# A change to a kernel

A Trainium2 kernel in Tile. Each change is traced through the code before it is run; then its result is given, and at the end why.

## The inputs

From the reference program:

~~~python
D_MODEL = 1024
BATCH = 1
SEQ = 1024
DEPTH = 2
MEM_LEN = 256
N_EVEN = (DEPTH + 1) // 2
N_ODD = DEPTH // 2
EPS = 1e-6
A_HEADS = 4
A_WIDTH = D_MODEL // 2
HEAD_DIM = A_WIDTH // A_HEADS
IDX_HEADS = 16
IDX_DIM = 64
TOPK_MAX = 256
Q_BLOCK = 128
ROPE_THETA = 500000.0
POOL_WINDOWS = (2, 4, 8, 16)
B_WIDTH = D_MODEL - A_WIDTH
POOL_GROUP = B_WIDTH // len(POOL_WINDOWS)
AB_SIZES = (A_WIDTH, A_WIDTH, A_WIDTH, B_WIDTH, IDX_HEADS * IDX_DIM, IDX_HEADS, IDX_DIM)
IN_AB = sum(AB_SIZES)
AB_SPLITS = [int(s) for s in np.cumsum(AB_SIZES)[:-1]]
D_CONV = D_MODEL
CONV_WIDTH = 31
C_HEADS = 4
C_HEAD_DIM = D_MODEL // C_HEADS
D_FF = -(-8 * D_MODEL // (3 * 256)) * 256
kernel_name = 'hybrid_dsa_pool_conformer_trunk'
_drawn_inputs = setup_inputs
def setup_inputs(seed: int = 0) -> dict:
    key = jax.random.key(seed)
    ks = iter(jax.random.split(key, 40))
    def dense(shape, fan_in):
        return jax.random.normal(next(ks), shape, jnp.float32) * fan_in ** -0.5
    def gain(shape):
        return 1.0 + 0.05 * jax.random.normal(next(ks), shape, jnp.float32)
    def bias(shape):
        return 0.02 * jax.random.normal(next(ks), shape, jnp.float32)
    return {
        'x': jax.random.normal(next(ks), (BATCH, SEQ, D_MODEL), jnp.float32),
        'mem': jax.random.normal(next(ks), (BATCH, MEM_LEN, D_MODEL), jnp.float32),
        'norm_mix': gain((DEPTH, D_MODEL)),
        'norm_cross': gain((DEPTH, D_MODEL)),
        'norm_mem': gain((DEPTH, D_MODEL)),
        'norm_ffn': gain((DEPTH, D_MODEL)),
        'w_in_ab': dense((N_EVEN, D_MODEL, IN_AB), D_MODEL),
        'a_q_norm': gain((N_EVEN, HEAD_DIM)),
        'a_k_norm': gain((N_EVEN, HEAD_DIM)),
        'pool_w': dense((N_EVEN, len(POOL_WINDOWS), POOL_GROUP, POOL_GROUP), POOL_GROUP),
        'pool_scale': gain((N_EVEN, B_WIDTH)),
        'w_out_ab': dense((N_EVEN, D_MODEL, D_MODEL), D_MODEL),
        'conv_w_in': dense((N_ODD, D_MODEL, 2 * D_CONV), D_MODEL),
        'conv_b_in': bias((N_ODD, 2 * D_CONV)),
        'conv_dw_w': dense((N_ODD, CONV_WIDTH, D_CONV), CONV_WIDTH),
        'conv_dw_b': bias((N_ODD, D_CONV)),
        'conv_ln_g': gain((N_ODD, D_CONV)),
        'conv_ln_b': bias((N_ODD, D_CONV)),
        'conv_w_out': dense((N_ODD, D_CONV, D_MODEL), D_CONV),
        'cross_wq': dense((DEPTH, D_MODEL, D_MODEL), D_MODEL),
        'cross_wk': dense((DEPTH, D_MODEL, D_MODEL), D_MODEL),
        'cross_wv': dense((DEPTH, D_MODEL, D_MODEL), D_MODEL),
        'cross_q_norm': gain((DEPTH, C_HEAD_DIM)),
        'cross_k_norm': gain((DEPTH, C_HEAD_DIM)),
        'cross_wo': dense((DEPTH, D_MODEL, D_MODEL), D_MODEL),
        'ffn_w_gate': dense((DEPTH, D_MODEL, D_FF), D_MODEL),
        'ffn_w_up': dense((DEPTH, D_MODEL, D_FF), D_MODEL),
        'ffn_w_down': dense((DEPTH, D_FF, D_MODEL), D_FF),
    }
def setup_inputs(seed=0):
    import zlib
    import numpy as np
    out = dict(_drawn_inputs(seed))
    spreads = {}
    factors = {'norm_cross': 8.0,
     'norm_mem': 5.986,
     'a_q_norm': 8.0,
     'a_k_norm': 8.0,
     'conv_b_in': 5.572,
     'conv_dw_b': 3.254,
     'conv_ln_b': 6.386,
     'cross_q_norm': 8.0,
     'cross_k_norm': 8.0}
    for name, (base, spread) in spreads.items():
        noise = np.random.default_rng([zlib.crc32(name.encode()), seed]).standard_normal(out[name].shape)
        drawn = base * np.exp(spread * noise) if base else spread * noise
        out[name] = __import__('jax').numpy.asarray(drawn.astype(out[name].dtype))
    for name, factor in factors.items():
        out[name] = (out[name] * factor).astype(out[name].dtype)
    return out
~~~

## The kernel

This version passes the check below. Parts that the changes do not touch are left out, as marked.

~~~python
import math
from contextlib import ExitStack, contextmanager
import numpy as np
import concourse.bass as bass
import concourse.tile as tile
from concourse import mybir
from concourse.masks import make_identity
from concourse._compat import with_exitstack
F32 = mybir.dt.float32
F32R = mybir.dt.float32r
U32 = mybir.dt.uint32
I32 = mybir.dt.int32
AF = mybir.ActivationFunctionType
ALU = mybir.AluOpType
AX = mybir.AxisListType
P = 128
T = 1024
D = 1024
NK = D // P
HALF = 512
EPS = 1e-6
TOPK = 256
FILL = -3.4028234663852886e38
NEG = -1.0e37
NF = 22
MEM = 256
TAPS = 31
WINDOWS = (2, 4, 8, 16)
V_MIX, V_CROSS, V_MEM, V_FFN = 0, 16, 32, 48
V_AQ, V_AK, V_PS = 64, 65, 66
V_CB, V_DW, V_DB, V_LG, V_LB = 70, 86, 86 + 248, 342, 350
V_CQ, V_CK = 358, 362
NV = 366
@with_exitstack
def trunk_kernel(ctx: ExitStack, tc: tile.TileContext, io, dbg=None):
    nc = tc.nc
    uid = [0]
    def nm(s):
        uid[0] += 1
        return f"{s}_{uid[0]}"
    def pool(stack, name, **kw):
        return stack.enter_context(tc.tile_pool(name=name, bufs=1, reuse_waits="tile", **kw))
    PSUM = bass.MemoryType.PSUM
    cpool = ctx.enter_context(tc.tile_pool(name="const", bufs=1))
    com = pool(ctx, "common")
    dpool = ctx.enter_context(tc.tile_pool(name="spill", bufs=1, space=bass.MemoryType.DRAM))
    ps = pool(ctx, "ps", space=PSUM)
    def A(shape=(P, 1024), dt=F32, name="a"):
        return com.tile(list(shape), dt, tag="A", bufs=24, name=nm(name))
    def H(tag, shape=(P, 512), dt=F32):
        return com.tile(list(shape), dt, tag=tag, bufs={"sq": 3, "acc": 2, "xt": 3}[tag], name=nm(tag))
    def tiny(n=4, dt=F32, name="t"):
        return cpool.tile([P, 8], dt, tag="tiny", bufs=32, name=nm(name))[:, :n]
    def G(shape=(P, 512), name="g"):
        return ps.tile(list(shape), F32, tag="G", bufs=3, name=nm(name))
    def B(shape=(P, 512), name="b"):
        return ps.tile(list(shape), F32, tag="B", bufs=1, name=nm(name))
    def tap(name, ap):
        if dbg is not None and name in dbg:
            nc.sync.dma_start(dbg[name], ap)
    vecs = cpool.tile([P, NV], F32, name="vecs")
    nc.sync.dma_start(vecs, io["vecs"])
    ident = cpool.tile([P, P], F32, name="ident")
    make_identity(nc, ident)
    ones = cpool.tile([P, 1], F32, name="ones")
    nc.vector.memset(ones, 1.0)
    neghalf = cpool.tile([P, 8], F32, name="neghalf")
    nc.vector.memset(neghalf, -0.5)
    def vcol(c):
        return vecs[:, c:c + 1]
    def hs(half):
        return slice(half * HALF, (half + 1) * HALF)
    def tk(t):
        return slice(t * P, (t + 1) * P)
    def split(hi, lo, src, lo_eng=None):
        nc.scalar.activation(hi, src, AF.Copy)
        (lo_eng or nc.vector).tensor_tensor(lo, src, hi.bitcast(F32), op=ALU.subtract)
    class Stream:
        def __init__(self, alloc, ahead):
            self.src, self.alloc, self.ahead, self.made, self.at = [], alloc, ahead, [], 0
        def add(self, src, shape=(NK, P), eng=None):
            self.src.append((src, shape, eng))
        def _make(self):
            src, shape, eng = self.src[len(self.made)]
            n = shape[0] * shape[1]
            raw = com.tile([P] + list(shape), F32, tag="raw", bufs=2, name=nm("raw"))
            nc.sync.dma_start(raw, src)
            w = self.alloc(n)
            hi, lo = (w[:, i].rearrange("p (a b) -> p a b", b=shape[1]) for i in range(2))
            split(hi, lo, raw, eng)
            self.made.append((hi, lo))
        def prefetch(self, n):
            while len(self.made) < min(len(self.src), self.at + n):
                self._make()
        def next(self):
            self.prefetch(1 + self.ahead)
            w = self.made[self.at]
            self.made[self.at] = None
            self.at += 1
            return w
    W = Stream(lambda n: com.tile([P, 2, n], F32R, tag="w", bufs=4, name=nm("w")), 2)
    PL = nc.gpsimd
    def add_kv(l, eng):
        for m in range(NK):
            W.add(io["wk"][l, m], eng=eng)
        for n in range(2):
            for kp in range(4):
                W.add(io["wv"][l, n, kp], (2, HALF), eng)
    add_kv(0, PL)
    W.add(io["w_ikw"], (NK, 80), PL)
    for m in range(16):
        W.add(io["w0"][m], eng=PL)
    for kp in range(4):
        W.add(io["w0v"][kp], (2, HALF), PL)
    for g in range(4):
        W.add(io["w0"][16 + g], eng=PL)
    def add_ffn(l, chunks):
        for f in chunks:
            W.add(io["w_gate"][l, f])
            W.add(io["w_up"][l, f])
    def add_each(w):
        for m in range(w.shape[0]):
            W.add(w[m])
    def add_cross(l):
        for w in ("wq", "wq", "wo", "wo"):
            add_each(io[w][l])
    TAIL = [(f, f + 1) for f in range(18, NF, 2)]
    add_each(io["w_out"])
    add_cross(0)
    add_ffn(0, range(NF))
    add_ffn(0, TAIL[0])
    add_each(io["conv_in"])
    add_ffn(0, range(TAIL[1][0], NF))
    add_kv(1, None)
    add_each(io["conv_in"])
    add_each(io["conv_out"])
    add_each(io["wq"][1])
    add_each(io["conv_out"])
    for w in ("wq", "wo", "wo"):
        add_each(io[w][1])
    add_ffn(1, range(NF))
    def mm3(out, lhs, rhs, first, last):
        (lh, ll), (rh, rl) = lhs, rhs
        nc.tensor.matmul(out, lh, rh, start=first, stop=False)
        nc.tensor.matmul(out, lh, rl, start=False, stop=False)
        nc.tensor.matmul(out, ll, rh, start=False, stop=last)
    def gemm_tile(out, w, xs, half, order=range(NK), cut=slice(None)):
        hi, lo = w
        for n, k in enumerate(order):
            xh, xl = xs(k, half)
            mm3(out, (hi[:, k], lo[:, k]), (xh[:, cut], xl[:, cut]), n == 0, n == NK - 1)
    def rstd_of(ss, n, inv, post=None):
        ms, rs = tiny(n, name="ms"), tiny(n, name="rs")
        nc.vector.tensor_scalar(ms, ss, inv, EPS, op0=ALU.mult, op1=ALU.add)
        nc.gpsimd.tensor_tensor(rs, ms, neghalf[:, :n], op=ALU.pow)
        if post is not None:
            nc.vector.tensor_scalar_mul(rs, rs, post)
        return rs
    def token_sums(out, src, n):
        for t in range(n // P):
            nc.tensor.matmul(out[:, t:t + 1], src[:, tk(t)], ones, start=True, stop=True)
    def broadcast(out, rs, cols):
        for i, c in enumerate(cols):
            nc.tensor.matmul(out[:, tk(i)], rs[:, c:c + 1].to_broadcast([P, P]), ident, start=True, stop=True)
    def sum_squares(src, n):
        acc = H("acc")
        for k in range(NK):
            d = acc if k == 0 else H("sq")
            nc.scalar.activation(d[:, :n], src(k), AF.Square)
            if k:
                nc.vector.tensor_tensor(acc[:, :n], acc[:, :n], d[:, :n], op=ALU.add)
        return acc
    def rms(src, n, gcol, dst):
        acc = sum_squares(src, n)
        nt = n // P
# ... lines 176 to 180 left out
        for k in range(NK):
            t = H("xt")
            nc.vector.scalar_tensor_tensor(t[:, :n], src(k), vcol(gcol + k), bc[:, :n], op0=ALU.mult, op1=ALU.mult)
            hi, lo = dst(k)
            split(hi, lo, t[:, :n])
    def pairs(name):
        made = {}
        def get(k, half):
            if (k, half) not in made:
                made[k, half] = A((P, 2, HALF), F32R, name)
            t = made[k, half]
            return t[:, 0], t[:, 1]
        return get
    def normer(h, gcol, name):
        xn = pairs(name)
        return xn, lambda half: rms(lambda k: h(k, half), HALF, gcol, lambda k: xn(k, half))
    def ordered(tile_of, after=None):
        ws = {}
        for lo in (0, 4):
            for half in range(2):
                for m in range(lo, lo + 4):
                    if m not in ws:
                        ws[m] = W.next()
                    tile_of(m, half, ws[m])
                    if half:
                        del ws[m]
                if lo and after:
                    after(half)
    def load_mem(new):
        mem = [new((P, 4, MEM), F32, "mem") for _ in range(2)]
        for i in range(2):
            nc.sync.dma_start(mem[i], io["memT"][:, 4 * i:4 * i + 4])
        return mem
    def norm_mem(l, mem, new):
        mh = [new((P, 4, MEM), F32R, "mh") for _ in range(2)]
        ml = [new((P, 4, MEM), F32R, "ml") for _ in range(2)]
        rms(lambda k: mem[k // 4][:, k % 4], MEM, V_MEM + 8 * l,
            lambda k: (mh[k // 4][:, k % 4], ml[k // 4][:, k % 4]))
        return mh, ml
    def cross_k(l, mhl, kT):
        mh, ml = mhl
        for hd in range(4):
            acc = H("acc")
            for j in range(2):
                m = 2 * hd + j
                w = W.next()
                p = G(name="pk")
                for k in range(NK):
# ... lines 229 to 239 left out
            for j in range(2):
                m = 2 * hd + j
                nc.vector.tensor_tensor(kT[m // 4][:, m % 4], kT[m // 4][:, m % 4], bc[:, :MEM], op=ALU.mult)
    def cross_v(l, mhl, v):
        mh, ml = mhl
        for n in range(2):
            pv = [G(name="pv") for _ in range(2)]
            for kp in range(4):
                w = W.next()
                for kk in range(2):
                    k = 2 * kp + kk
# ... lines 251 to 255 left out
    def mixer0(right):
        st = ExitStack()
        psx = pool(st, "psx0", space=PSUM)
        def X(name="px"):
            return psx.tile([P, 1024], F32, tag="X", bufs=2, name=nm(name))
        p0 = ExitStack()
        mp = pool(p0, "mem0")
        def M(shape, dt, name):
            return mp.tile(list(shape), dt, name=nm(name))
        mem = load_mem(M)
        W.prefetch(1)
        xt = [A(name="x") for _ in range(NK)]
        for half in range(2):
            for k in range(NK):
                nc.sync.dma_start(xt[k][:, hs(half)], io["xT"][:, k, hs(half)])
        xn, norm = normer(lambda k, half: xt[k][:, hs(half)], V_MIX, "xn")
        mhl = norm_mem(0, mem, M)
        norm(0)
        kvd = [dpool.tile([P, T], F32, name=f"kvd{i}") for i in range(4)]
        kv = [M((P, 4, MEM), F32, "kT") for _ in range(2)] + [M((P, T), F32, "cv") for _ in range(2)]
        cross_k(0, mhl, kv[:2])
        norm(1)
        cross_v(0, mhl, kv[2:])
        for i in range(4):
            nc.sync.dma_start(kvd[i], kv[i].rearrange("p a b -> p (a b)") if i < 2 else kv[i])
# ... lines 281 to 284 left out
        ciq, siq = (ikp.tile([P, T], F32, name=n) for n in ("ciq", "siq"))
        ikh, ikl = (ikp.tile([P, T], F32R, name=n) for n in ("ikh", "ikl"))
        swap8 = [(i + 8) % 16 if i < 16 else i for i in range(32)]
        swap16 = [(i + 16) % 32 for i in range(32)]
        wk = W.next()
        ikr = A(name="ikr")
        for half in range(2):
            p = G(name="pik")
            gemm_tile(p[:80], wk, xn, half)
            nc.scalar.activation(ikr[:80, hs(half)], p[:80], AF.Copy)
        nc.sync.dma_start(ciq, io["rope_i"][0])
        nc.sync.dma_start(siq, io["rope_i"][1])
        def iq_gemm(m):
            w = W.next()
            pa, pb = G(name="pia"), G(name="pib")
            gemm_tile(pa[:, :256], w, xn, 0, cut=slice(256, 512))
            gemm_tile(pb, w, xn, 1)
            iq = A((P, T - TOPK), name="iq")
            nc.scalar.activation(iq[:, :256], pa[:, :256], AF.Copy)
            nc.scalar.activation(iq[:, 256:], pb, AF.Copy)
            return iq
        iqs = iq_gemm(0)
        iw = cpool.tile([P, 8, 16], F32, name="iw")
# ... lines 308 to 321 left out
        QI = T - TOPK
        lo64, hi64 = slice(0, 64), slice(64, 128)
        sc = {i: scp.tile([P, (i + 1) * P], F32, name=f"sc{i}") for i in range(2, 8)}
        for m in range(8):
# ... lines 326 to 337 left out
            for i in range(2, 8):
                nk = (i + 1) * P
                for j, own in enumerate((lo64, hi64)):
# ... lines 341 to 346 left out
                    r = ikp.tile([P, nk], F32, tag="r", bufs=3, name=nm("r"))
# ... lines 348 to 359 left out
        BATCH = ((5, 6, 7), (2, 3, 4))
        keyp = pool(st, "keys")
        junk = [keyp.tile([P, T], U16, name=f"junk{i}") for i in range(2)]
        key = {i: keyp.tile([P, (i + 1) * P], U16, name=f"key{i}") for i in range(2, 8)}
# ... lines 364 to 367 left out
        def top_k(bt):
            n = len(bt)
            def col(dt, name):
                return cpool.tile([P, n], dt, name=nm(name))
            cnt, cand, flip, low, sgn, off = (col(d, nme) for d, nme in (
                (F32, "cnt"), (U32, "cand"), (U32, "flip"), (F32, "low"), (F32, "sgn"), (F32, "off")))
            def count(data, scalar, out=cnt):
                for b, i in enumerate(bt):
                    turn[0] ^= 1
                    nc.vector.tensor_scalar(junk[turn[0]][:, :(i + 1) * P], data(i), scalar(b), None, op0=ALU.is_ge,
                                            op1=ALU.add, accum_out=out[:, b:b + 1])
            def at(t):
                return lambda b: t[:, b:b + 1].bitcast(F32)
            def upper(i):
                return key[i].bitcast(BF16)
            count(upper, lambda b: 0.0)
            nc.vector.tensor_scalar(flip.bitcast(I32), cnt, float(TOPK), -1.0, op0=ALU.is_lt, op1=ALU.mult)
            nc.vector.tensor_scalar(cand, flip, 1 << 30, None, op0=ALU.bitwise_xor)
            for bit in range(30, 15, -1):
                count(upper, at(cand))
# ... lines 388 to 390 left out
                else:
                    nc.vector.tensor_tensor(cand, flip, cand, op=ALU.bitwise_xor)
            nc.vector.tensor_scalar(flip, cand, 1, None, op0=ALU.bitwise_and)
            nc.vector.tensor_scalar(sgn, flip, -2.0, 1.0, op0=ALU.mult, op1=ALU.add)
            nc.vector.tensor_scalar(off, flip, 65535.0, None, op0=ALU.mult)
            nc.vector.tensor_scalar(cand, cand, 0xFFFF0000, None, op0=ALU.bitwise_and)
            for b, i in enumerate(bt):
                nk = (i + 1) * P
# ... lines 399 to 406 left out
            for bit in range(15, -1, -1):
                count(lambda i: key[i], at(low))
                nc.vector.tensor_scalar(flip.bitcast(F32), cnt, float(TOPK), -float(1 << bit), op0=ALU.is_lt, op1=ALU.mult)
                if bit:
# ... lines 411 to 415 left out
            nc.vector.tensor_tensor(cand, cand, flip, op=ALU.bitwise_or)
            count(lambda i: sc[i], at(cand))
            return {i: (at(cand)(b), cnt[:, b:b + 1]) for b, i in enumerate(bt)}
        p2 = ExitStack()
        pp = pool(p2, "proj")
        cqk, sqk = (pp.tile([32, T], F32, name=n) for n in ("cqk", "sqk"))
        nc.sync.dma_start(cqk, io["rope_q"][0])
        nc.sync.dma_start(sqk, io["rope_q"][1])
        poolw = pp.tile([P, 4, P], F32, name="poolw")
        nc.sync.dma_start(poolw, io["pool_w"])
        poolrc = pp.tile([P, 4, 16], F32, name="poolrc")
        nc.sync.dma_start(poolrc, io["pool_rc"])
        rsq = cpool.tile([P, 8, 4], F32, name="rsq")
        qd = dpool.tile([P, 8, 4, P], F32, name="qd")
        bd = [dpool.tile([P, T], F32, name=f"bd{h}") for h in range(4)]
        def ptile(name):
            return pp.tile([P, T], F32, tag="t", bufs=3, name=nm(name))
        def rope(t):
            for half in range(2):
                sh = H("xt")[:32]
                th = t[:32, hs(half)]
                nc.vector.stream_shuffle(sh, th, swap16)
                nc.gpsimd.tensor_tensor(th, th, cqk[:, hs(half)], op=ALU.mult)
                nc.gpsimd.tensor_tensor(sh, sh, sqk[:, hs(half)], op=ALU.mult)
                nc.vector.tensor_tensor(th, th, sh, op=ALU.add)
        kT = []
        for which in range(2):
            for hd in range(4):
                w = W.next()
                t = ptile("qk") if which else A(name="k")
                rss = []
                for half in range(2):
                    p = G(name="pqk")
                    if True:
                        gemm_tile(p, w, xn, half)
                    nc.scalar.activation(t[:, hs(half)], p, AF.Copy, scale=vcol(V_AQ if which else V_AK))
                    sq = H("sq")
                    nc.scalar.activation(sq, p, AF.Square)
                    ss = B(name="ss")
                    token_sums(ss, sq, HALF)
                    rss.append(rstd_of(ss[:, :4], 4, 1.0 / P, post=P ** -0.5 if which else None))
                    if which:
                        nc.vector.tensor_copy(rsq[:, 4 * half:4 * half + 4, hd], rss[-1])
# ... lines 459 to 462 left out
                else:
# ... lines 464 to 468 left out
                    tap(f"k{hd}", t)
        wv = [W.next() for kp in range(4)]
        v = [A((P, 2, HALF), name="v") for _ in range(4)]
        for kt in range(8):
            p = G(name="pv")
            for k in range(NK):
                xh, xl = xn(k, kt // 4)
                mm3(p, (xh[:, tk(kt % 4)], xl[:, tk(kt % 4)]), (wv[k // 2][0][:, k % 2], wv[k // 2][1][:, k % 2]),
                    k == 0, k == NK - 1)
            nc.scalar.activation(v[kt // 2][:, kt % 2], p, AF.Copy)
        for g in range(4):
            w = W.next()
            u = ptile("qk")
            for half in range(2):
                p = G(name="pu")
                gemm_tile(p, w, xn, half)
                nc.scalar.activation(u[:, hs(half)], p, AF.Copy)
            cur, s = u, 1
# ... lines 487 to 503 left out
        p4 = ExitStack()
        ap = pool(p4, "attend")
        diag = cpool.tile([P, P], F32, name="diag")
        nc.gpsimd.memset(diag, 0.0)
        nc.gpsimd.affine_select(diag, diag, pattern=[[-1, P]], compare_op=ALU.is_ge, fill=NEG, base=0, channel_multiplier=1)
        oa = [[(A((P, 2, HALF), F32R, "oh"), A((P, 2, HALF), F32R, "ol")) for _ in range(2)] for _ in range(2)]
        def attend(i, bias):
            nk = (i + 1) * P
            qb = ap.tile([P, 4, P], F32, tag="qb", bufs=3, name=nm("qb"))
            nc.sync.dma_start(qb, qd[:, i])
            mx, nb, sm, rc = (tiny(4, name=n) for n in ("mx", "nb", "sm", "rc"))
            po = B((P, 4, P), name="po")
            for hd in range(4):
                p = X("pl")
                for c in range(0, nk, 512):
                    n = min(512, nk - c)
                    nc.tensor.matmul(p[:, c:c + n], qb[:, hd], kT[hd][:, c:c + n], start=True, stop=True)
                l = ap.tile([P, nk], F32, tag="L", bufs=4, name=nm("L"))
                if i == 0 or i == 1:
                    if i:
                        nc.vector.tensor_copy(l[:, :P], p[:, :P])
                    nc.vector.tensor_tensor(l[:, tk(i)], p[:, tk(i)], diag, op=ALU.add)
                    nc.vector.tensor_reduce(mx[:, hd:hd + 1], l, axis=AX.X, op=ALU.max)
                else:
                    nc.vector.tensor_tensor_reduce(out=l, in0=p[:, :nk], in1=bias, op0=ALU.add, op1=ALU.max, scale=1.0,
                                                   scalar=FILL, accum_out=mx[:, hd:hd + 1])
                c1 = slice(hd, hd + 1)
                nc.vector.scalar_tensor_tensor(nb[:, c1], mx[:, c1], -1.0, rsq[:, i, c1], op0=ALU.mult, op1=ALU.mult)
                nc.scalar.activation(l, l, AF.Exp, scale=rsq[:, i, c1], bias=nb[:, c1], accum_out=sm[:, c1])
                nc.vector.reciprocal(rc[:, c1], sm[:, c1])
                nc.gpsimd.tensor_scalar(l, l, rc[:, c1], 1.0, op0=ALU.mult, op1=ALU.mult)
                for k0 in range(0, i + 1, 4):
                    n = min(4, i + 1 - k0)
                    pt = G((P, 4, P), name="pt")
                    for kt in range(n):
                        nc.tensor.transpose(pt[:, kt], l[:, tk(k0 + kt)], ident)
                    pT = H("xt", (P, 4, P))
                    nc.scalar.activation(pT[:, :n], pt[:, :n], AF.Copy)
                    for kt in range(n):
                        kk = k0 + kt
                        nc.tensor.matmul(po[:, hd], v[kk // 2][:, kk % 2, tk(hd)], pT[:, kt], start=kk == 0, stop=kk == i)
            half, c = i // 4, tk(i % 4)
            for hp in range(2):
                oh, ol = oa[half][hp]
                split(oh[:, :, c], ol[:, :, c], po[:, 2 * hp:2 * hp + 2])
        for i in range(2):
            attend(i, None)
        for bt in BATCH:
            found = top_k(bt)
            for i in bt:
                v256, least = found[i]
                nk = (i + 1) * P
                e, pre = A((P, nk), name="eq"), A((P, nk), name="pre")
                nc.vector.tensor_scalar(e, sc[i], v256, None, op0=ALU.is_equal)
                nc.vector.tensor_tensor_scan(pre, e, e, 0.0, op0=ALU.add, op1=ALU.max)
                al = tiny(1, name="al")
# ... lines 560 to 563 left out
                tap(f"bias{i}", sc[i])
                attend(i, sc[i])
        p4.close()
        st.close()
        hst = ExitStack()
        hp = pool(hst, "h0")
        ht = [hp.tile([P, T], F32, name=nm("h")) for _ in range(NK)]
        def h(m, half):
            return ht[m][:, hs(half)]
        kvp = pool(right, "kv0", side="right")
        kv = [kvp.tile([P, T], F32, name=nm("kv")) for i in range(4)]
        for i in range(4):
            nc.sync.dma_start(kv[i], kvd[i])
        kv = [t.rearrange("p (a b) -> p a b", b=MEM) for t in kv[:2]], kv[2:]
        ob = pairs("ob")
        for g in range(4):
            b = com.tile([P, T], F32, tag="raw", bufs=2, name=nm("b"))
            nc.sync.dma_start(b, bd[g])
            for half in range(2):
                split(*ob(4 + g, half), b[:, hs(half)])
        def osrc(k, half):
            if k >= 4:
                return ob(k, half)
            oh, ol = oa[half][k // 2]
            return oh[:, k % 2], ol[:, k % 2]
        hn, norm = normer(h, V_CROSS, "hn")
        def out_tile(m, half, w):
            xr = H("xt")
            nc.sync.dma_start(xr, io["xT"][:, m, hs(half)])
            p = G(name="pw")
            gemm_tile(p, w, osrc, half, [4, 5, 6, 7, 0, 1, 2, 3])
            nc.vector.tensor_tensor(h(m, half), p, xr, op=ALU.add)
        ordered(out_tile, norm)
        return hst, h, hn, kv
    def X(shape=(P, 512), name="px"):
        return psx[0].tile(list(shape), F32, tag="X", bufs=4, name=nm(name))
    def cross(l, hn, kv):
        kT, v = kv
        o = pairs("o")
        ready = {}
        work = []
        def q(half):
            for hd in range(4):
                qg = A((P, 2, HALF), name="qg")
                acc = H("acc")
                for j in range(2):
                    p = G(name="pq")
                    gemm_tile(p, W.next(), hn, half)
                    nc.scalar.activation(qg[:, j], p, AF.Copy, scale=vcol(V_CQ + 2 * l + j))
                    d = H("sq") if j else acc
                    nc.scalar.activation(d, p, AF.Square)
                nc.vector.tensor_tensor(acc, acc, d, op=ALU.add)
                ss = B(name="ss")
                token_sums(ss, acc, HALF)
                ready[hd, half] = qg, rstd_of(ss[:, :4], 4, 1.0 / 256, post=256 ** -0.5)
        def softmax(hd, half, pe):
            qg, rs = ready.pop((hd, half))
            mx, nb, sm, rc = (tiny(4, name=n) for n in ("mx", "nb", "sm", "rc"))
            for tp in range(2):
                lg = X((P, 2, MEM), name="lg")
                for tt in range(2):
                    for j in range(2):
                        m = 2 * hd + j
                        nc.tensor.matmul(lg[:, tt], qg[:, j, tk(2 * tp + tt)], kT[m // 4][:, m % 4],
                                         start=j == 0, stop=j == 1)
                t2 = slice(2 * tp, 2 * tp + 2)
                nc.vector.tensor_reduce(mx[:, t2], lg, axis=AX.X, op=ALU.max)
                nc.vector.scalar_tensor_tensor(nb[:, t2], mx[:, t2], -1.0, rs[:, t2], op0=ALU.mult, op1=ALU.mult)
                for tt in range(2):
                    t = 2 * tp + tt
                    nc.scalar.activation(pe[:, t], lg[:, tt], AF.Exp, scale=rs[:, t:t + 1], bias=nb[:, t:t + 1],
                                         accum_out=sm[:, t:t + 1])
                nc.vector.reciprocal(rc[:, t2], sm[:, t2])
                for t in range(2 * tp, 2 * tp + 2):
                    nc.gpsimd.tensor_scalar(pe[:, t], pe[:, t], rc[:, t:t + 1], 1.0, op0=ALU.mult, op1=ALU.mult)
        def values(hd, half, pe, pT):
            for mc in range(2):
                pt = X((P, 4, P), name="cpt")
                for t in range(4):
                    nc.tensor.transpose(pt[:, t], pe[:, t, tk(mc)], ident)
                nc.vector.tensor_copy(pT[:, mc], pt.rearrange("p a b -> p (a b)"))
            for j in range(2):
                po = X(name="po")
                for mc in range(2):
                    nc.tensor.matmul(po, v[mc][:, tk(2 * hd + j)], pT[:, mc], start=mc == 0, stop=mc == 1)
                split(*o(2 * hd + j, half), po)
        def attend(half):
            last = None
            for hd in range(4):
                pe, pT = A((P, 4, MEM), name="pe"), A((P, 2, HALF), name="pT")
                softmax(hd, half, pe)
                if last:
                    values(*last)
                last = hd, half, pe, pT
            values(*last)
        return o, q, attend
    def residual(z, h, half):
        for m in range(NK):
            p = G(name="pr")
            gemm_tile(p, W.next(), z, half)
            nc.vector.tensor_tensor(h(m, half), h(m, half), p, op=ALU.add)
    class FFN:
        def __init__(self, l, h, xn, down):
            self.h, self.xn, self.hid, self.wgu, self.wd = h, xn, {}, {}, {}
            self.st = ExitStack()
            wdp = pool(self.st, f"wd{l}")
            self.WD = Stream(lambda n: wdp.tile([P, 2, n], F32R, tag="wd", bufs=2, name=nm("wd")), 2)
            for f in down:
                self.WD.add(io["w_down"][l, f], (1, D))
        def up(self, f, half, last):
            if f not in self.wgu:
                self.wgu[f] = W.next(), W.next()
            pg, pu = X(name="pg"), X(name="pu")
            gemm_tile(pg, self.wgu[f][0], self.xn, half)
            sl = H("xt")
            nc.scalar.activation(sl, pg, AF.Silu)
            gemm_tile(pu, self.wgu[f][1], self.xn, half)
            nc.vector.tensor_tensor(sl, pu, sl, op=ALU.mult)
            t = A((P, 2, HALF), F32R, "hid")
            split(t[:, 0], t[:, 1], sl)
            self.hid[f, half] = t
            if last:
                del self.wgu[f]
        def down(self, grp, half, last):
            for f in grp:
                if f not in self.wd:
                    self.wd[f] = self.WD.next()
            for m in range(NK):
                p = G(name="pd")
                for n, f in enumerate(grp):
                    t = self.hid[f, half]
                    mm3(p, (self.wd[f][0][:, 0, tk(m)], self.wd[f][1][:, 0, tk(m)]), (t[:, 0], t[:, 1]),
                        n == 0, n == len(grp) - 1)
                hm = self.h(m, half)
                nc.vector.tensor_tensor(hm, hm, p, op=ALU.add)
            if last:
                for f in grp:
                    del self.wd[f]
        def groups(self, chunks):
            for f0 in chunks[::2]:
                grp = (f0, f0 + 1)
                if f0 == 0:
                    for half in range(2):
                        for f in grp:
                            self.up(f, half, half)
                else:
                    for f in grp:
                        for half in range(2):
                            self.up(f, half, half)
                for half in range(2):
                    self.down(grp, half, half)
    def conv_in(xn, half, dst):
        for m in range(NK):
            wa, wg = W.next(), W.next()
            pg, pa = G(name="pg"), G(name="pa")
            gemm_tile(pg, wg, xn, half)
            sg = H("xt")
            nc.scalar.activation(sg, pg, AF.Sigmoid, bias=vcol(V_CB + 8 + m))
            gemm_tile(pa, wa, xn, half)
            nc.vector.scalar_tensor_tensor(dst(m), pa, vcol(V_CB + m), sg, op0=ALU.add, op1=ALU.mult)
    def taps(cw, src, dst, by_pool):
        def dve(m, acc):
            for s in range(TAPS):
                cut, x = src(m, s)
                wcol = vcol(V_DW + 8 * (TAPS - 1 - s) + m)
                if s == 0:
                    nc.vector.tensor_scalar_mul(acc, x, wcol)
                else:
                    nc.vector.scalar_tensor_tensor(acc[:, cut], x, wcol, acc[:, cut], op0=ALU.mult, op1=ALU.add)
                yield
            nc.scalar.activation(dst(m), acc, AF.Identity, bias=vcol(V_DB + m))
        def gps(m, acc, pr):
            for s in range(TAPS):
                cut, x = src(m, s)
                wcol = vcol(V_DW + 8 * (TAPS - 1 - s) + m)
                if s == 0:
                    nc.scalar.activation(acc, x, AF.Copy, scale=wcol)
                else:
                    d = pr[s % len(pr)][:, cut]
                    nc.scalar.activation(d, x, AF.Copy, scale=wcol)
                    nc.gpsimd.tensor_tensor(acc[:, cut], acc[:, cut], d, op=ALU.add)
                yield
            nc.scalar.activation(dst(m), acc, AF.Identity, bias=vcol(V_DB + m))
        def chain(steps):
            for g in steps:
                yield from g
        todo = [m for m in range(NK) if m not in by_pool]
        lanes = [chain([dve(m, cw[0][:, j]) for m in todo[j::2]]) for j in range(2)]
        lanes.append(chain([gps(m, cw[1][:, 0], (cw[1][:, 1], cw[2][:, 0])) for m in by_pool]))
        while lanes:
            lanes = [g for g in lanes if next(g, lanes) is not lanes]
    def layer_norm(src, dst):
        acc = H("acc")
        nc.vector.tensor_tensor(acc, src(0), src(1), op=ALU.add)
        for m in range(2, NK):
            nc.vector.tensor_tensor(acc, acc, src(m), op=ALU.add)
        st = B(name="st")
        token_sums(st, acc, HALF)
        mu = tiny(4, name="mu")
        nc.vector.tensor_scalar_mul(mu, st[:, :4], 1.0 / D)
        bc = B(name="bmu")
        broadcast(bc, mu, range(4))
        for m in range(NK):
            nc.vector.tensor_tensor(src(m), src(m), bc, op=ALU.subtract)
        acc = sum_squares(src, HALF)
        st = B(name="st")
        token_sums(st, acc, HALF)
        rs = rstd_of(st[:, :4], 4, 1.0 / D)
        bc = B(name="brs")
        broadcast(bc, rs, range(4))
        for m in range(NK):
            t = H("xt")
            nc.vector.tensor_tensor(t, src(m), bc, op=ALU.mult)
            nc.scalar.activation(t, t, AF.Silu, scale=vcol(V_LG + m), bias=vcol(V_LB + m))
            split(*dst(m), t)
    stop = (dbg or {}).get("stop", 99)
    def finish(h, half):
        for m in range(NK):
            nc.sync.dma_start(io["out"][:, m, hs(half)], h(m, half))
    def done(h):
        for half in range(2):
            finish(h, half)
    PAD = TAPS - 1
    @contextmanager
    def later(n):
        at = tc.cur_priority
        tc.cur_priority = at + n
        yield
        tc.cur_priority = at
    right, pst = ExitStack(), ExitStack()
    hst, h, hn, kv = mixer0(right)
    if stop <= 1:
        done(h)
        hst.close()
        return right.close()
    psx = [pool(pst, "psx", space=PSUM)]
    o, q, attend = cross(0, hn, kv)
    for half in range(2):
        q(half)
        attend(half)
    right.close()
    xf, norm = normer(h, V_FFN, "xf")
    for half in range(2):
        residual(o, h, half)
        norm(half)
    if stop <= 2:
        done(h)
        hst.close()
        return pst.close()
    hd = [dpool.tile([P, T], F32, name=f"hd{m}") for m in range(NK)]
    xc, cnorm = normer(h, V_MIX + 8, "xc")
    def after0(half):
        cnorm(half)
        for m in range(NK):
            nc.sync.dma_start(hd[m][:, hs(half)], h(m, half))
    t1, late = TAIL[0], TAIL[1:]
    F = FFN(0, h, xf, [f for f in range(t1[0])] + 2 * [f for t in TAIL for f in t])
    F.groups(range(t1[0]))
    for t in TAIL:
        for f in t:
            F.up(f, 0, True)
        F.down(t, 0, True)
    for f in t1:
        F.up(f, 1, True)
    after0(0)
    F.down(t1, 1, True)
    cw = [A((P, 2, HALF), name="cw") for _ in range(3)]
    for t in cw:
        nc.gpsimd.memset(t[:, 0, :1], 0.0)
    glu = [A((P, 2, HALF), name="glu") for _ in range(4)]
    def glu0(m):
        return glu[m // 2][:, m % 2]
    conv_in(xc, 0, glu0)
    gh = cw[2][:, 1, :NK * PAD].rearrange("p (m t) -> p m t", t=PAD)
    for m in range(NK):
        nc.scalar.activation(gh[:, m], glu0(m)[:, HALF - PAD:], AF.Copy)
    with later(3000):
        taps(cw, lambda m, s: (slice(s, HALF), glu0(m)[:, :HALF - s]), glu0, (1, 3, 5))
    mhl = norm_mem(1, load_mem(A), A)
    for t in late:
        for f in t:
            F.up(f, 1, True)
        F.down(t, 1, True)
    after0(1)
    F.st.close()
    hst.close()
    hst = ExitStack()
    hp = pool(hst, "h1")
    ha = [hp.tile([P, HALF], F32, name=nm("ha")) for _ in range(NK)]
    gb = [hp.tile([P, PAD + HALF], F32, tag="hb", bufs=NK, name=nm("gb")) for _ in range(NK)]
    kvp = pool(right, "kv1", side="right")
    kv = ([kvp.tile([P, 4, MEM], F32, name=nm("kT")) for _ in range(2)],
          [kvp.tile([P, T], F32, name=nm("cv")) for _ in range(2)])
    cross_k(1, mhl, kv[0])
    cross_v(1, mhl, kv[1])
    for m in range(NK):
        nc.scalar.activation(gb[m][:, :PAD], gh[:, m], AF.Copy)
    def glu1(m):
        return gb[m][:, PAD:]
    conv_in(xc, 1, glu1)
    z = pairs("z")
    layer_norm(glu0, lambda m: z(m, 0))
    hb = [hp.tile([P, PAD + HALF], F32, tag="hb", bufs=NK, name=nm("hb"))[:, :HALF] for _ in range(NK)]
    def h(m, half):
        return (ha, hb)[half][m]
    def conv_out(half):
        for m in range(NK):
            xr = H("xt")
            nc.sync.dma_start(xr, hd[m][:, hs(half)])
            p = G(name="pc")
            gemm_tile(p, W.next(), z, half)
            nc.vector.tensor_tensor(h(m, half), p, xr, op=ALU.add)
    hn, norm = normer(h, V_CROSS + 8, "hn")
    o, q, attend = cross(1, hn, kv)
    conv_out(0)
    norm(0)
    q(0)
    attend(0)
    taps(cw, lambda m, s: (slice(0, HALF), gb[m][:, PAD - s:PAD - s + HALF]), glu1, (1, 3, 5))
    layer_norm(glu1, lambda m: z(m, 1))
    conv_out(1)
    norm(1)
    q(1)
    attend(1)
    right.close()
    xf, norm = normer(h, V_FFN + 8, "xf")
    for half in range(2):
        residual(o, h, half)
        norm(half)
    F = FFN(1, h, xf, range(NF))
    F.groups(range(20))
    for half in range(2):
        for f in (20, 21):
            F.up(f, half, half)
        F.down((20, 21), half, half)
        finish(h, half)
    F.st.close()
    hst.close()
    pst.close()
def _blocks(w):
    k, m = w.shape
    return w.reshape(k // P, P, m // P, P).transpose(2, 1, 0, 3)
def _moving(w):
    n = w.shape[1]
    return w.reshape(4, 2, P, n // 512, 512).transpose(3, 0, 2, 1, 4)
def _cols(v):
    return v.reshape(-1, P).T
def _rope_tables(rot, rows):
    half = rot // 2
    inv = np.power(np.float32(500000.0), -np.arange(half, dtype=np.float32) * np.float32(2.0) / np.float32(rot))
    ang = np.arange(T, dtype=np.float32)[None, :] * inv.astype(np.float32)[:, None]
    cos, sin = np.cos(ang).astype(np.float32), np.sin(ang).astype(np.float32)
    c, s = np.ones((rows, T), np.float32), np.zeros((rows, T), np.float32)
    for r in range(0, rows, 64 if rot == 16 else 32):
        c[r:r + half], c[r + half:r + rot] = cos, cos
        s[r:r + half], s[r + half:r + rot] = -sin, sin
    return np.stack([c, s])
def host_arrays(x, mem, norm_mix, norm_cross, norm_mem, norm_ffn, w_in_ab, a_q_norm, a_k_norm, pool_w, pool_scale,
                w_out_ab, conv_w_in, conv_b_in, conv_dw_w, conv_dw_b, conv_ln_g, conv_ln_b, conv_w_out, cross_wq,
                cross_wk, cross_wv, cross_q_norm, cross_k_norm, cross_wo, ffn_w_gate, ffn_w_up, ffn_w_down):
# ... lines 924 to 927 left out
    a["vecs"] = np.concatenate(
        [_cols(v) for v in (norm_mix, norm_cross, norm_mem, norm_ffn, a_q_norm, a_k_norm, pool_scale, conv_b_in,
                            conv_dw_w, conv_dw_b, conv_ln_g, conv_ln_b, cross_q_norm, cross_k_norm)], axis=1)
    a["w0"] = _blocks(np.concatenate([w[:, 2048:3072], w[:, 512:1024], w[:, 0:512], w[:, 1536:2048]], axis=1))
# ... lines 932 to 940 left out
    ci = _blocks(conv_w_in[0])
    a["conv_in"] = np.stack([ci[:NK], ci[NK:]], axis=1).reshape(2 * NK, P, NK, P)
    a["conv_out"] = _blocks(conv_w_out[0])
    a["wq"] = np.stack([_blocks(v) for v in cross_wq])
    a["wk"] = np.stack([_blocks(v) for v in cross_wk])
# ... lines 946 to 951 left out
def build(arrays, dbg_shapes=None, stop=99):
    import concourse.bacc as bacc
    nc = bacc.Bacc("TRN2", target_bir_lowering=False, num_devices=1)
    io = {k: nc.dram_tensor(f"in_{k}", v.shape, mybir.dt.from_np(v.dtype), kind="ExternalInput").ap()
          for k, v in arrays.items()}
    io["out"] = nc.dram_tensor("out_0_dram", (P, NK, T), F32, kind="ExternalOutput").ap()
    dbg = {"stop": stop}
    for k, shape in (dbg_shapes or {}).items():
        dbg[k] = nc.dram_tensor(f"dbg_{k}", shape, F32, kind="ExternalOutput").ap()
    with tile.TileContext(nc, schedule_with_timeline_sim=True) as tc:
        trunk_kernel(tc, io, dbg)
    return nc
def kernel(**inputs):
    from concourse.bass_utils import run_bass_kernel_spmd
    arrays = host_arrays(**{k: np.asarray(v) for k, v in inputs.items()})
    nc = build(arrays)
    r = run_bass_kernel_spmd(nc, [{f"in_{k}": v for k, v in arrays.items()}], core_ids=[0])
    out = r.results[0]["out_0_dram"]
    return np.ascontiguousarray(out.transpose(1, 0, 2).reshape(D, T).T).reshape(1, T, D)
~~~

## The check

Each version is built for the chip and then run in the instruction-level simulator with its race detector on. The run must end, and the outputs must be finite and agree with the reference within bounds. A version can fail by a data race, a semaphore race, a deadlock, NaN or inf, wrong values, a read of memory that it has not written, or a refusal by the build. The simulator fills memory that was never written with NaN and refuses most reads of bytes that still belong to an earlier tile. Tile gives a tile its slot at its first write; tiles of one tag take their slots in the order in which the code first writes them, while other ready work may be reordered; a deadlock over slots is found when the kernel is built.

## Change 1, to the kernel above

~~~diff
--- before.py
+++ after.py
@@ -132,8 +132,9 @@
     add_each(io["conv_in"])
     add_ffn(0, range(TAIL[1][0], NF))
     add_kv(1, None)
-    add_each(io["conv_in"])
+    add_each(io["conv_in"][:12])
     add_each(io["conv_out"])
+    add_each(io["conv_in"][12:])
     add_each(io["wq"][1])
     add_each(io["conv_out"])
     for w in ("wq", "wo", "wo"):
@@ -602,7 +603,7 @@
         o = pairs("o")
         ready = {}
         work = []
-        def q(half):
+        def q(half, between=None):
             for hd in range(4):
                 qg = A((P, 2, HALF), name="qg")
                 acc = H("acc")
@@ -616,6 +617,8 @@
                 ss = B(name="ss")
                 token_sums(ss, acc, HALF)
                 ready[hd, half] = qg, rstd_of(ss[:, :4], 4, 1.0 / 256, post=256 ** -0.5)
+                if between and hd in between:
+                    next(between[hd], None)
         def softmax(hd, half, pe):
             qg, rs = ready.pop((hd, half))
             mx, nb, sm, rc = (tiny(4, name=n) for n in ("mx", "nb", "sm", "rc"))
@@ -647,13 +650,15 @@
                 for mc in range(2):
                     nc.tensor.matmul(po, v[mc][:, tk(2 * hd + j)], pT[:, mc], start=mc == 0, stop=mc == 1)
                 split(*o(2 * hd + j, half), po)
-        def attend(half):
+        def attend(half, between=None):
             last = None
             for hd in range(4):
                 pe, pT = A((P, 4, MEM), name="pe"), A((P, 2, HALF), name="pT")
                 softmax(hd, half, pe)
                 if last:
                     values(*last)
+                if between and hd in between:
+                    between[hd]()
                 last = hd, half, pe, pT
             values(*last)
         return o, q, attend
@@ -712,8 +717,8 @@
                             self.up(f, half, half)
                 for half in range(2):
                     self.down(grp, half, half)
-    def conv_in(xn, half, dst):
-        for m in range(NK):
+    def conv_in(xn, half, dst, tiles=range(NK), between=None):
+        for m in tiles:
             wa, wg = W.next(), W.next()
             pg, pa = G(name="pg"), G(name="pa")
             gemm_tile(pg, wg, xn, half)
@@ -721,6 +726,8 @@
             nc.scalar.activation(sg, pg, AF.Sigmoid, bias=vcol(V_CB + 8 + m))
             gemm_tile(pa, wa, xn, half)
             nc.vector.scalar_tensor_tensor(dst(m), pa, vcol(V_CB + m), sg, op0=ALU.add, op1=ALU.mult)
+            if between and m in between:
+                next(between[m], None)
     def taps(cw, src, dst, by_pool):
         def dve(m, acc):
             for s in range(TAPS):
@@ -761,6 +768,7 @@
         token_sums(st, acc, HALF)
         mu = tiny(4, name="mu")
         nc.vector.tensor_scalar_mul(mu, st[:, :4], 1.0 / D)
+        yield
         bc = B(name="bmu")
         broadcast(bc, mu, range(4))
         for m in range(NK):
@@ -769,6 +777,7 @@
         st = B(name="st")
         token_sums(st, acc, HALF)
         rs = rstd_of(st[:, :4], 4, 1.0 / D)
+        yield
         bc = B(name="brs")
         broadcast(bc, rs, range(4))
         for m in range(NK):
@@ -839,10 +848,11 @@
         nc.scalar.activation(gh[:, m], glu0(m)[:, HALF - PAD:], AF.Copy)
     with later(3000):
         taps(cw, lambda m, s: (slice(s, HALF), glu0(m)[:, :HALF - s]), glu0, (1, 3, 5))
-    mhl = norm_mem(1, load_mem(A), A)
     for t in late:
         for f in t:
             F.up(f, 1, True)
+        if t == late[0]:
+            mhl = norm_mem(1, load_mem(A), A)
         F.down(t, 1, True)
     after0(1)
     F.st.close()
@@ -860,9 +870,9 @@
         nc.scalar.activation(gb[m][:, :PAD], gh[:, m], AF.Copy)
     def glu1(m):
         return gb[m][:, PAD:]
-    conv_in(xc, 1, glu1)
     z = pairs("z")
-    layer_norm(glu0, lambda m: z(m, 0))
+    ln = layer_norm(glu0, lambda m: z(m, 0))
+    conv_in(xc, 1, glu1, range(6), {2: ln, 3: ln, 4: ln})
     hb = [hp.tile([P, PAD + HALF], F32, tag="hb", bufs=NK, name=nm("hb"))[:, :HALF] for _ in range(NK)]
     def h(m, half):
         return (ha, hb)[half][m]
@@ -877,12 +887,15 @@
     o, q, attend = cross(1, hn, kv)
     conv_out(0)
     norm(0)
-    q(0)
-    attend(0)
-    taps(cw, lambda m, s: (slice(0, HALF), gb[m][:, PAD - s:PAD - s + HALF]), glu1, (1, 3, 5))
-    layer_norm(glu1, lambda m: z(m, 1))
-    conv_out(1)
-    norm(1)
+    conv_in(xc, 1, glu1, range(6, NK))
+    with later(2000):
+        taps(cw, lambda m, s: (slice(0, HALF), gb[m][:, PAD - s:PAD - s + HALF]), glu1, (1, 3, 5))
+    ln = layer_norm(glu1, lambda m: z(m, 1))
+    q(0, {1: ln, 2: ln, 3: ln})
+    def second():
+        conv_out(1)
+        norm(1)
+    attend(0, {1: second})
     q(1)
     attend(1)
     right.close()
~~~

### Trace

1. The hunks, in order.
- Hunk 1: the second `conv_in` weight group in `W` is split into blocks 0–11, then `conv_out`, then blocks 12–15. Tags `raw`, `w`.
- Hunk 2: `q` steps a generator after chosen heads. Tags `B`, `acc`, `sq`, `xt`, `tiny`, `A`.
- Hunk 3: `attend` calls a function after a chosen head. Tags `A`, `G`, `xt`, `hb`.
- Hunk 4: `conv_in` takes a tile range and steps a generator.
- Hunk 5: `layer_norm` becomes a generator with two yields.
- Hunk 6: `norm_mem(1, ...)` moves between `F.up` and `F.down` of `late[0]`. Tag `A`.
- Hunk 7: half-0 `layer_norm` runs inside `conv_in` tiles 0–5.
- Hunk 8: tiles 6–7 follow `norm(0)`; `taps` gets later priority; half-1 `layer_norm` runs inside `q(0)`; `conv_out(1)` and `norm(1)` run inside `attend(0)`.

The deciding lines of `rms`, `cross_k` and `cross_v` are partly left out.

2. Weight order. `conv_in` holds 16 interleaved blocks, two per m. Consumption after `add_kv(1)`: tiles 0–5 take 12, `conv_out(0)` 8, tiles 6–7 take 4 (blocks 12–15 belong to m=6, 7), `q(0)` 8, `second` 8 `conv_out`, `q(1)` 8 `wq`, residuals 16 `wo`. The list reads `conv_in[:12]`, `conv_out`, `conv_in[12:]`, `wq`, `conv_out`, `wq`, `wo`, `wo`: an exact match. `norm_mem` shows no `W.next()`.

3. Are both generators run to the end? Two yields need three `next` calls. `{2: ln, 3: ln, 4: ln}` over `range(6)` gives three; `{1: ln, 2: ln, 3: ln}` over hd 0–3 gives three. The third call runs the final loop and `next(..., None)` absorbs the stop. `z(m,0)` is written at m=4, before `conv_out(0)`; `z(m,1)` at hd=3, before `second`. `taps` is traced after tiles 6–7 write `glu1(6)`, `glu1(7)`, and before `ln` first steps.

4. Tags held across a yield. At yield 1, `st` (B, one slot) was last read by `tensor_scalar_mul(mu, ...)`; at yield 2 by `rstd_of`. `acc` ends at `token_sums`. In `q` the step follows `rstd_of(ss...)`, so the order of B tiles ss, st, ss, bmu, st, ss, brs has each one finished before the next. Only `mu` and `rs` cross a yield. `tiny` has 32 slots; `q(0)` makes 8 plus `mu`, `ms`, `rs`; four of them wait for `softmax`, and `attend(0)` adds 16 plus 2 from `norm(1)`: 29 in the window, under 32.

5. Tag `hb`, 8 slots for `gb` then `hb`. `hb[m]` is first written in `conv_out(1)` within `second`; `gb[m]` is last read in the final loop of `ln` at hd=3 of `q(0)`, traced earlier. No cycle forms here.

6. Tag `A`, 24 slots of 4096 bytes per partition, around hunk 6. `TAIL` = (18,19),(20,21), so `late` = [(20,21)]. Live in trace order: `xf` half 1 (8), `xc` half 0 (8) until `conv_in(xc,0)` ends, `cw` 3, `glu` 4: 23 during `conv_in`, as before. Afterwards 15. `F.up(20,1)` adds one hid (16); `F.up(21,1)` reads `xf` half 1 last, then writes a hid: 9 live. `mem` 2, `mh` 2, `ml` 2: 15. `after0(1)` adds 8 `xc` after hid and `mem` are gone: 7+4+8 = 19. The `mem` loads are ready early, but tiles of one tag are first written in code order, so they follow hid 21.

7. Tag `A`, hunk 7. After `cross_v`, `mh`/`ml` die: `cw` 3 + `glu` 4 + `xc` half 1 (8) = 15. The third step writes `z(0..7,0)`: 23 at most, and `glu[m//2]` is released after every second m. After it: 3+8+8 = 19. `conv_out(0)` frees `z` half 0: 11. `norm(0)` writes 8 `hn`: 19. Tiles 6–7 end `xc`: 11.

8. Tag `A`, `q(0)`. Live: `cw` 3, `hn` half 0 8. qg0 → 12, qg1 → 13. Step one of `ln` reads all `glu1`, so `taps` completes; `taps` allocates no A tile, and it holds the last access to `cw` (`gh` was read earlier), so `cw` frees: 10. qg2 → 11, qg3 → 12, and `hn` half 0 ends with the last gemm: 4. Eight `z(m,1)`: 12.

9. Tag `A`, `attend(0)`. The line `pe, pT = A(...), A(...)` creates both, but `pT` is written only in `values`. Write order: pe0, pe1, pT0, o0, o1, then `second`. hd=0: pe0 → 13, qg0 freed → 12. hd=1: pe1 → 13, → 12; `values(0)`: pT0 13, pe0 freed 12, o0, o1 → 14, pT0 freed 13. `second`: `conv_out(1)` reads all eight z, freed at m=7: 5; `norm(1)` needs all `h(m,1)`, so its 8 `hn` follow: 13. Is pT1, created before `hn` half 1 but written after, a trap? The slot is given at first write, and writes follow code order, so pT1 holds nothing meanwhile. hd=2: pe2, pT1, o2, o3 → at most 16; hd=3 and the tail end at o 8 + hn 8 = 16 plus transient 2. `q(1)`: four qg → 20, `hn` frees → 12; `attend(1)` adds 8 o, peak under 24.

10. Does `later(2000)` starve or cycle? `taps` uses only `cw`, `gb`, `vecs`. Work of `q(0)` hd 0–1 goes first when ready; `acc` of `ln` waits on `taps` by a true read dependency. `q` hd=2's `H("acc")` is written after it in code order, so it waits, and `taps` depends on nothing in `q`. The wait resolves. Likewise the half-0 `ln` waits on the first `taps`, which needs only `glu0`, `cw` and `vecs`.

11. In-place hazards. `taps` reads `gb[m][:, PAD-s:PAD-s+HALF]` and writes `dst(m)` only after all 31 taps through `acc`; each chunk reads its own `gb[m]` only. `layer_norm` subtracts in place on `glu0`, after `gh` was copied from it earlier in the trace. `gb[m][:, :PAD]` is written for all m before any tap.

12. PSUM and `xt`. G has 3 slots; `conv_in` uses `pg`, `pa`, both read before the step. `xt`: `sg` is consumed by the `scalar_tensor_tensor` before the step; `xr` per m in `second`. `X` holds nothing across `second`: `lg` ends in `softmax`, `po` in `split`. Bank total remains G 3 + B 1 + X 4 = 8. No pool, tag or buffer count changes, so SBUF space is unchanged, and no new operand form appears. `mhl` is assigned since `t == late[0]` holds on the only trip; `rms` there takes `acc`, `sq`, `xt`, B while `F.up` has finished with `sl`.

13. Weighing. Weight order matches, every generator is drained, and in the part traced above the A tag peaks at 23 of 24. The riskiest new access is `conv_out(1)` inside `second`, writing `hb` into slots of `gb` and reading `z(k,1)`; `q(0, {1: ln, 2: ln, 3: ln})` closes it, since its third step makes the last `gb` reads and all `z` writes beforehand. The residual risk is a slot deadlock at build under the scheduler's reordering. The version is expected to pass.

Verdict before the run: it passes the check (chance of passing: 80 in 100).

### Result

The version passed the check.

## Why change 1 passed

A near version deadlocked:

~~~text
DeadlockException: Deadlock detected!
Tile w_2317_14983 (needed by I-14984, InstActivation from kernel.py::76) is waiting for a slot of tag 'w' of pool 'common' (bufs=4); all of that tag's slots are held by w_2257_14698, w_2260_14730, w_2309_14917, w_2313_14950.
Tile raw_2324_15047 (needed by I-15048, InstDMACopy from kernel.py::87) is waiting for a slot of tag 'raw' of pool 'common' (bufs=2); all of that tag's slots are held by raw_2316_14981, raw_2320_15014.
Tile ss_2262_14761 (needed by I-14762, InstMatmult from kernel.py::162) is waiting for a slot of tag 'B' of pool 'ps' (bufs=1); all of that tag's slots are held by st_2252_14688.
[cut]
~~~

From that version to this one:

~~~diff
--- before.py
+++ after.py
@@ -769,7 +769,7 @@
         mu = tiny(4, name="mu")
         nc.vector.tensor_scalar_mul(mu, st[:, :4], 1.0 / D)
+        yield
         bc = B(name="bmu")
         broadcast(bc, mu, range(4))
-        yield
         for m in range(NK):
             nc.vector.tensor_tensor(src(m), src(m), bc, op=ALU.subtract)
@@ -777,6 +777,6 @@
         st = B(name="st")
         token_sums(st, acc, HALF)
+        rs = rstd_of(st[:, :4], 4, 1.0 / D)
         yield
-        rs = rstd_of(st[:, :4], 4, 1.0 / D)
         bc = B(name="brs")
         broadcast(bc, rs, range(4))
~~~

The tightest place is tag `B`, `bufs=1`, shared by `layer_norm` and by `q`, which now steps it for half 1; `conv_in`, which steps it for half 0, writes no `B` tile. The rule comes from the code and from Tile's slot order: a tile keeps its slot until its last traced access, and tiles of one tag are first written in code order. Both `yield` lines stand after the last read of `st` (`tensor_scalar_mul(mu, st[:, :4], ...)`, `rs = rstd_of(st[:, :4], ...)`) and before `bc = B(...)`, so no `B` tile crosses a yield; only `mu` and `rs` do.

The near version paused with `bc` still to be read, and again before `rstd_of` read `st`. The message names the second: `ss_2262_14761` waits for the slot held by `st_2252_14688`. `ss` is the tile of head 3 of `q`, traced between the second and third step: its number is ten past that of `st`, and one head of `q` names ten tiles up to `ss`, with the two `raw` and two `w` of its `W.next()` calls. The read that frees `st` is traced after `ss`, and `rstd_of` writes `tiny` tiles that follow those made from `ss`, which closes the cycle, since tiles of one tag are first written in code order; the message is cut before any line on `tiny`. The waits on `w` and `raw` are likely back-pressure from the stalled stream. `bc` held across the first yield did not stop this build: in tag `B` `st_2252` comes after `bc` and after head 2's `ss`, so both had given up the slot, and the subtractions that read `bc` write no new tile.

In the kernel before change 1 `layer_norm` ran without a break, so no other `B` tile came between. The chip is not run.

The trace in hindsight. The forecast was right. Step 4 decided it: it showed each `B` tile finished before the next. One count there is not fully backed, though its sum is right: "four of them wait for `softmax`, and `attend(0)` adds 16 plus 2 ... 29". From the first tile of `q(0)` the total is 8+3+16 = 27 plus the 2 assumed for `rms`, whose lines are left out, so that 2 is a guess. Steps 6, 7, 9 and 12 also lean on left-out lines of `rms`, `cross_k` and `cross_v`. Step 13 ranked `hb` as riskiest; the near run points to `B`. The pass settles the doubt about a slot deadlock at build.

To carry over. When a routine is cut by yields and stepped from other code, list the tiles of single-slot tags whose last read lies after each yield, and check whether the stepping code allocates that tag in between.
